# A change to a kernel

A Trainium2 kernel in Tile. Each change is traced through the code before it is run; then its result is given, and at the end why.

## The inputs

From the reference program:

~~~python
D_MODEL = 1024
BATCH = 1
SEQ = 512
DEPTH = 1
HEAD_DIM = 64
N_ATTN_HEADS = 8
N_HGRN_HEADS = 8
ATTN_WIDTH = N_ATTN_HEADS * HEAD_DIM
HGRN_WIDTH = N_HGRN_HEADS * HEAD_DIM
MIX_WIDTH = ATTN_WIDTH + HGRN_WIDTH
IN_PROJ_WIDTH = 3 * ATTN_WIDTH + 4 * HGRN_WIDTH
DILATED_CONFIGS = ((128, 1), (512, 4), (2048, 16))
ATTN_BLOCK = 128
HGRN_CHUNK = 32
N_GROUPS = 4
EXPERTS_PER_GROUP = 8
N_EXPERTS = N_GROUPS * EXPERTS_PER_GROUP
EXPERT_TOP_K = 2
D_EXPERT = 512
MOE_BLOCK = 128
EPS = 1e-6
DEPTH_2 = 2
GRID_W = 64
CTX_LEN = 256
N_EVEN = (DEPTH_2 + 1) // 2
N_ODD = DEPTH_2 // 2
D_FF = 4 * D_MODEL
N_MOD = 6
F32 = jnp.float32
MLA_HEADS = 8
MLA_NOPE = 64
MLA_ROPE = 32
MLA_V = 64
MLA_QK = MLA_NOPE + MLA_ROPE
MLA_Q_RANK = 3 * D_MODEL // 8
MLA_KV_RANK = D_MODEL // 4
ROPE_THETA = 10000.0
Q_BLOCK = 128
GLA_HEADS = 4
GLA_DK = 64
GLA_DV = 128
GLA_GATE_RANK = 16
GLA_GATE_NORM = 16.0
GLA_CHUNK = 64
GDN_HEADS = 8
GDN_DK = 64
GDN_DV = 128
GDN_CONV = 3
GDN_CHUNK = 64
def setup_inputs(seed=0):
    out = dict(first_inputs(seed))
    for name, value in second_inputs(seed + 1).items():
        if name != "x":
            out[name + "_2"] = value
    return out
def setup_inputs(seed=0):
    import zlib
    import numpy as np
    out = dict(_drawn_inputs(seed))
    spreads = {}
    factors = {'b_group': 4.838,
     'b_router': 4.939,
     'norm1_w_2': 2.678,
     'mla_q_norm_2': 8.0,
     'mla_w_uq_2': 3.189,
     'mla_kv_norm_2': 8.0,
     'gla_gate_bias_2': 8.0,
     'gla_o_norm_2': 7.632,
     'gdn_o_norm_2': 27.261,
     'norm2_w_2': 5.972}
    for name, (base, spread) in spreads.items():
        noise = np.random.default_rng([zlib.crc32(name.encode()), seed]).standard_normal(out[name].shape)
        drawn = base * np.exp(spread * noise) if base else spread * noise
        out[name] = jnp.asarray(drawn.astype(out[name].dtype))
    for name, factor in factors.items():
        out[name] = (out[name] * factor).astype(out[name].dtype)
    return out
~~~

## The kernel

This version passes the check below. Parts that the changes do not touch are left out, as marked.

~~~python
import math
from contextlib import ExitStack, contextmanager
import numpy as np
import concourse.bass as bass
import concourse.tile as tile
from concourse import mybir
F32 = mybir.dt.float32
F32R = mybir.dt.float32r
I32 = mybir.dt.int32
U32 = mybir.dt.uint32
AF = mybir.ActivationFunctionType
ALU = mybir.AluOpType
# ... lines 13 to 42 left out
def consts_moe():
# ... lines 44 to 49 left out
    c["first"] = r(np.concatenate([np.tile(8.0 - np.arange(4), 4), np.tile(8.0 - np.arange(8), 4)]))
# ... lines 51 to 86 left out
GROUPS = {"all": consts_all, "mix1": consts_mix1, "moe": consts_moe, "b2": consts_b2, "gdn": consts_gdn}
# ... lines 88 to 104 left out
class Ref:
    __slots__ = ("base", "d", "chain")
    def __init__(self, base, d, chain=()):
        self.base, self.d, self.chain = base, d, chain
    def __getitem__(self, k):
        return Ref(self.base, self.d[k], self.chain + (("__getitem__", (k,), {}),))
    def _do(self, f, a, k):
        return Ref(self.base, getattr(self.d, f)(*a, **k), self.chain + ((f, a, k),))
# ... lines 113 to 121 left out
    def real(self):
        r = self.base.make()
# ... lines 124 to 126 left out
    def region(self):
        row = self.base.row
        p0, f0 = divmod(self.d.offset, row)
        p1, f1 = p0, f0
        for st, n in self.d.ap:
            if st and st % row == 0:
                p1 += (n - 1) * (st // row)
            elif st > 0:
                f1 += (n - 1) * st
            elif st < 0:
                f0 += (n - 1) * st
        return p0, p1, f0, f1
class Base:
# ... lines 140 to 145 stand in the diff
        self.group = False
    def make(self):
        if self.t is None:
            self.t = self._make()
        return self.t
class Pool_:
    def __init__(self, rec, pool, psum=False):
        self.rec, self.pool, self.psum = rec, pool, psum
    def tile(self, shape, dtype, name=None, tag=None, bufs=1, padded_shape=None):
        k = dict(name=name, bufs=bufs)
        if tag is not None:
            k["tag"] = tag
        if padded_shape is not None:
            k["padded_shape"] = padded_shape
        row = int(np.prod(shape[1:]))
        key = (tuple(shape), dtype)
        d = self.rec.dummies.get(key)
        if d is None:
            d = self.rec.dummies[key] = self.rec.dummy.dram_tensor(f"d{len(self.rec.dummies)}", tuple(shape), dtype, kind="Internal").ap()
        tg = (id(self.pool), tag) if tag is not None else None
# ... lines 166 to 172 stand in the diff
    def __init__(self, rec, name):
        self.rec, self.name = rec, name
    def __getattr__(self, method):
        return lambda *a, **k: self.rec.call(self.name, method, a, k)
class Rec:
    ENG = ("tensor", "vector", "scalar", "gpsimd", "sync")
    def __init__(self, tc):
        import concourse.bacc as bacc
        self.tc, self.real = tc, tc.nc
        self.dummy = bacc.Bacc("TRN2", target_bir_lowering=False, num_devices=1)
        self.dummies = {}
# ... lines 184 to 189 stand in the diff
        b.t = ap
        return Ref(b, ap)
    def call(self, eng, method, a, k):
        if self.now:
            return self.emit(eng, method, a, k)
# ... lines 195 to 198 left out
        for n, v in k.items():
            if n in ("in_offset", "out_offset") and v is not None:
# ... lines 201 to 206 left out
        acc = eng == "tensor" and method == "matmul" and not (k.get("start") and k.get("stop"))
        if acc:
            out.base.group = True
        c, lat = self.cost(eng, method, a, k, out, reads)
        u = self.units[-1] if self.units else None
        if eng == "tensor" and u is not None and u.eng == "tensor" and u.key is out.base and u.cost < 3000:
            u.calls.append((eng, method, a, k))
            u.cost += c
# ... lines 215 to 221 stand in the diff
    def emit(self, eng, method, a, k):
        f = lambda v: v.real() if isinstance(v, Ref) else v
        kw = {}
        for n, v in k.items():
            if n in ("in_offset", "out_offset") and v is not None:
                v = bass.IndirectOffsetOnAxis(ap=v[0].real(), axis=v[1])
            kw[n] = f(v)
        return getattr(getattr(self.real, eng), method)(*[f(v) for v in a], **kw)
    def cost(self, eng, method, a, k, out, reads):
        n = int(np.prod(out.shape[1:])) if len(out.shape) > 1 else 1
        if eng == "tensor":
# ... lines 233 to 248 left out
        ps = out.base.psum or any(r.base.psum for r in reads)
        if eng == "vector":
# ... lines 251 to 257 left out
        if eng == "scalar":
# ... lines 259 to 264 left out
    def link(self):
        bases = []
        for u in self.units:
            u.pred, u.succ = {}, []
        for u in self.units:
            for ref, w in u.uses:
                b = ref.base
                if b.first is None:
                    b.first, b.acc = u.idx, []
                    bases.append(b)
                b.last = u.idx
                reg = ref.region()
                if b.group and u.eng == "tensor" and w:
                    reg = (reg[0], reg[1], 0, b.row)
                keep = []
                for v, r, vw in b.acc:
                    if v is not u and (w or vw) and r[0] <= reg[1] and reg[0] <= r[1] and r[2] <= reg[3] and reg[2] <= r[3]:
                        lat = 0.0 if v.eng == u.eng else (v.lat if vw else min(v.lat, LAT))
                        u.pred[v.idx] = max(u.pred.get(v.idx, 0.0), lat)
                    if not (w and v is not u and reg[0] <= r[0] and r[1] <= reg[1] and reg[2] <= r[2] and r[3] <= reg[3]):
                        keep.append((v, r, vw))
                b.acc = keep
                b.acc.append((u, reg, w))
        for u in self.units:
            u.refs = u.uses
            u.uses = {id(r.base): r.base for r, _ in u.uses if r.base.tag is not None}
            for b in u.uses.values():
                b.left += 1
# ... lines 293 to 299 stand in the diff
        U = self.units
        N = len(U)
        bases = self.link()
        tags = {}
        for b in bases:
            if b.tag is not None:
                bufs, prof = tags.setdefault(b.tag, (b.bufs, np.zeros(N + 1, np.int32)))
                prof[b.first:b.last + 1] += 1
        for t, (bufs, prof) in tags.items():
            if prof.max() > bufs:
                at = int(prof.argmax())
                names = sorted({b.name for b in bases if b.tag == t and b.first <= at <= b.last})
                raise ValueError(f"{t[1]}: {prof.max()} tiles of {bufs} in use: {names}")
        self.peak = {t[1]: (int(p.max()), n) for t, (n, p) in tags.items()}
        free = {t: [0.0] * bufs for t, (bufs, _) in tags.items()}
        eng = {e: 0.0 for e in self.ENG}
        wait = {e: [] for e in self.ENG}
        can = {e: [] for e in self.ENG}
        stuck = {t: [] for t in tags}
# ... lines 319 to 335 stand in the diff
                for t in {b.tag for b in new}:
                    k = sum(b.tag == t for b in new)
                    bufs, prof = tags[t]
                    if len(free[t]) < k or cur < u.idx and int(prof[cur:u.idx].max()) + k > bufs:
                        return None, t
                    at = max(at, heapq.nsmallest(k, free[t])[-1])
            return at, None
        while len(order) < N:
            best = None
            for e in self.ENG:
                w, c, now = wait[e], can[e], eng[e]
# ... lines 347 to 357 stand in the diff
                    p, i = heapq.heappop(c)
                    if done[i]:
                        continue
                    at, t = tiles(U[i])
                    if t is not None:
# ... lines 363 to 369 stand in the diff
                    if st <= now or len(put) >= 4:
# ... lines 371 to 376 stand in the diff
                for t in stuck:
                    for p, i in stuck[t]:
                        heapq.heappush(can[U[i].eng], (p, i))
                    stuck[t] = []
                if not any(can.values()):
                    raise ValueError("nothing can go on")
                st, t = tiles(U[cur])
                if t is not None:
                    raise ValueError(f"no tile for {U[cur].calls[0][:2]} of {t}")
                best = (max(st, eng[U[cur].eng], U[cur].ready), cur, U[cur].eng)
            st, i, e = best
            u = U[i]
            u.start = st
            end = st + u.cost
            eng[e] = end if e != "sync" else st + u.cost
            order.append(i)
            done[i] = 1
            old = cur
            for b in u.uses.values():
# ... lines 396 to 401 stand in the diff
                heapq.heappop(free[b.tag])
            while cur < N and done[cur]:
                cur += 1
            again = set()
            for b in u.uses.values():
# ... lines 407 to 412 stand in the diff
                    heapq.heappush(free[b.tag], b.end)
                    again.add(b.tag)
# ... lines 415 to 421 stand in the diff
                for _ in range(6):
                    if stuck[t]:
                        p, j = heapq.heappop(stuck[t])
                        heapq.heappush(can[U[j].eng], (p, j))
            for s, lat in u.succ:
                v = U[s]
# ... lines 428 to 434 stand in the diff
        if not self.units:
            return
        order = self.schedule()
        for i in order:
            for c in self.units[i].calls:
                self.emit(*c)
        for u in self.units:
            for ref, _ in u.refs:
                b = ref.base
                b.first, b.acc, b.group, b.left, b.end, b.live = None, [], False, 0, 0.0, False
                if not b.dram:
                    b.tag = None
        self.units = []
class Stream:
# ... lines 449 to 452 left out
    def t(self, w=None, dt=F32, name="t"):
        return self.sb.tile([P, w or self.T], dt, name=self.b.nm(name), tag="t", bufs=self.b.nt, padded_shape=[P, 512])
# ... lines 455 to 480 left out
    def mm3(self, out, ah, al, bh, bl, first, last, skip=False):
        mm = self.nc.tensor.matmul
        mm(out, ah, bh, start=first, stop=False, skip_group_check=skip)
        mm(out, ah, bl, start=False, stop=False, skip_group_check=skip)
        mm(out, al, bh, start=False, stop=last, skip_group_check=skip)
    def gemmT(self, units, xs, evict, k0=0, cols=256):
# ... lines 487 to 489 left out
        for u, W in enumerate(units):
# ... lines 491 to 493 left out
            else:
                pg = [self.pq()[:, :T] for _ in range(M)]
# ... lines 496 to 507 left out
    def gemmN(self, units, xs, evict):
        xh, xl = xs
        NB = self.T // P
        for u, W in enumerate(units):
            q = [self.pq() for _ in range(NB // 2)]
# ... lines 513 to 525 left out
    def rstds(self, groups, n, heads=1):
        nc, c, T = self.nc, self.c, self.T
        NB, G = T // P, len(groups)
        ps = self.pq()
        ind = c["ch64"] if heads == 2 else c["ones"][:, :1]
        w = NB * heads * G
        psv = ps[:, :w].rearrange("p (t g h) -> p t g h", t=NB, h=heads)
        for g, tiles in enumerate(groups):
            acc = [None, None]
            for k, x in enumerate(tiles):
                q = self.t(name="sq")
                nc.scalar.activation(q, x, AF.Square)
                i = k % 2
                if acc[i] is None:
                    acc[i] = q
                else:
                    (nc.gpsimd if i else nc.vector).tensor_add(acc[i], acc[i], q)
            acc = [a for a in acc if a is not None]
            for t in range(NB):
                for i, a in enumerate(acc):
                    nc.tensor.matmul(psv[:, t, g], a[:, t * P:(t + 1) * P], ind, start=i == 0, stop=i == len(acc) - 1)
        sm = self.sb.tile([P, 3, w], F32, name=self.b.nm("rs"), tag="rs", bufs=6, padded_shape=[P, 3, 32])
        r = self.newton(sm, ps[:, :w], n)
        rv = r.rearrange("p (t g h) -> p t g h", t=NB, h=heads)
        def spread(g):
            pb = self.pq()
            for h in range(heads):
                d = self.t(name="dg")
                nc.vector.tensor_mul(d.rearrange("p (t j) -> p t j", j=P), c["ident"][:, None, :].to_broadcast([P, NB, P]),
                                     rv[:, :, g, h:h + 1].to_broadcast([P, NB, P]))
                nc.tensor.matmul(pb[:, :T], c["ones"] if heads == 1 else c["half"][:, h * P:(h + 1) * P], d,
                                 start=h == 0, stop=h == heads - 1)
            return pb[:, :T]
        return spread
    def newton(self, sm, ss, n):
        nc = self.nc
        m, r, u = (sm[:, i] for i in range(3))
        nc.vector.tensor_scalar(m, ss, 1.0 / n, EPS, op0=ALU.mult, op1=ALU.add)
# ... lines 564 to 566 left out
        nc.vector.scalar_tensor_tensor(u, u, -0.5, r, op0=ALU.mult, op1=ALU.mult)
# ... lines 568 to 595 left out
class B:
# ... lines 597 to 603 left out
    def start(self):
        nc, tc = self.nc, self.tc
        e = self.es.enter_context
        pool = lambda name, **k: Pool_(nc, e(tc.tile_pool(name=name, bufs=1, **k)), "space" in k)
        self.cp, self.wp, self.ps = pool("cp"), pool("wp"), pool("ps", space=PSUM)
        nc.real.scalar.preload_act_table_set("natural_log_exp_and_others")
        self.c = {}
        self.consts(self.cp, "all")
        self.c["rst64"], self.c["rst64r"] = self.c["r64"][:, :512], self.c["r64"][:, 1:513]
# ... lines 613 to 627 left out
    def mixer1(self, s, out):
        nc, tc, I, c = self.nc, self.tc, self.I, self.c
        x = self.x_tiles("x", load="xT")
        self.consts(self.sb, "mix1")
        vv = s.sb.tile([P, 28], F32, name="m1vec")
        nc.sync.dma_start(vv, I["vec1"])
        g1, ga, gh_, gam = vv[:, 0:8], vv[:, 8:12], vv[:, 12:16], vv[:, 16:24]
        xs = s.norm(x, g1)
        lbt = s.sb.tile([P, 6, 4], F32, name="lbt")
        mx, e0, e1, lb, oml = (lbt[:, i] for i in range(5))
        nc.vector.tensor_max(mx, gam[:, 0:4], gam[:, 4:8])
        nc.vector.tensor_sub(e0, gam[:, 0:4], mx)
        nc.vector.tensor_sub(e1, gam[:, 4:8], mx)
        nc.scalar.activation(lbt[:, 1:3], lbt[:, 1:3], AF.Exp)
        nc.vector.tensor_add(mx, e0, e1)
        nc.vector.reciprocal(mx, mx)
        nc.vector.tensor_mul(lb, e0, mx)
        nc.vector.tensor_mul(oml, e1, mx)
        W = I["w_in"]
        hT, iN = s.blk(12, name="hT"), [s.t(512, name="iN") for _ in range(4)]
        s.gemmT([W[u] for u in range(6, 12)], xs, lambda m, p: (
            nc.vector.tensor_scalar(hT[m], p, -80.0, None, op0=ALU.max) if 4 <= m < 8 else s.copy(hT[m], p)))
        s.gemmN([W[12], W[13]], xs, lambda u, t, p: s.copy(iN[t][:, u * 256:(u + 1) * 256], p))
        mix = [None] * 8
        qkT, vN = self.x_tiles("qk"), [s.t(512, name="vN") for _ in range(4)]
        self.hgrn(s, hT, iN, lb, oml, gh_, mix)
        s.gemmT([W[u] for u in range(0, 4)], xs, lambda m, p: s.copy(qkT[m], p))
        s.gemmN([W[4], W[5]], xs, lambda u, t, p: s.copy(vN[t][:, u * 256:(u + 1) * 256], p))
        self.attn1(s, qkT, vN, ga, mix)
        x = self.x_tiles("x", load="xT")
        mh = s.split_all(mix)
        s.gemmT([I["w_out"][u] for u in range(4)], mh, lambda m, p: nc.vector.tensor_add(x[m], x[m], p))
        out += x
    def attn1(self, s, qkT, vN, ga, mix):
        nc, tc, c = self.nc, self.tc, self.c
        ao = s.blk(4, name="ao")
        for hp in range(4):
            bias = [s.t(name="ab") for _ in range(2)]
            for a in range(2):
                h = 2 * hp + a
                nc.vector.scalar_tensor_tensor(bias[a], c["dist"], c["slope"][:, h:h + 1], c["logm"], op0=ALU.mult, op1=ALU.add)
            po = s.pq()
            for i in range(4):
                n = (i + 1) * P
                prs, pTs = [], []
                for a in range(2):
# ... lines 674 to 679 left out
                    nc.vector.tensor_tensor_reduce(pr[:, :n], ss[:, :n], bias[a][:, 512 - n:], 0.125, -3.0e38,
                                                   op0=ALU.add, op1=ALU.max, accum_out=sm[:, 0:1])
                    nc.vector.tensor_scalar(sm[:, 1:2], sm[:, 0:1], -1.0, None, op0=ALU.mult)
                    nc.scalar.activation(pr[:, :n], pr[:, :n], AF.Exp, bias=sm[:, 1:2], accum_out=sm[:, 2:3])
                    nc.vector.reciprocal(sm[:, 3:4], sm[:, 2:3])
                    nc.vector.tensor_scalar(pr[:, :n], pr[:, :n], sm[:, 3:4], None, op0=ALU.mult)
# ... lines 686 to 697 left out
        r = s.rstds([ao], 512)(0)
        for k in range(4):
            nc.vector.scalar_tensor_tensor(ao[k], ao[k], ga[:, k:k + 1], r, op0=ALU.mult, op1=ALU.mult)
            mix[k] = ao[k]
    def hgrn(self, s, hT, iN, lb, oml, gain, mix):
# ... lines 703 to 710 left out
        for p in range(4):
# ... lines 712 to 719 left out
            nc.vector.tensor_tensor_scan(b, c["rst32"], f, 0.0, ALU.mult, ALU.add)
# ... lines 721 to 732 left out
            nc.vector.scalar_tensor_tensor(ke, sn, oml[:, p:p + 1], ke, op0=ALU.mult, op1=ALU.mult)
            nc.vector.scalar_tensor_tensor(ki, sn, oml[:, p:p + 1], ki, op0=ALU.mult, op1=ALU.mult)
# ... lines 735 to 753 left out
            St = [s.t(name="S") for _ in range(2)]
# ... lines 755 to 757 left out
            for n in range(1, NCH - 1):
                nc.vector.scalar_tensor_tensor(S(n), S(n - 1), dec[:, n:n + 1], dSn(n), op0=ALU.mult, op1=ALU.add)
# ... lines 760 to 778 left out
                            nc.tensor.matmul(po[r:r + 64, n * C:(n + 1) * C], S(n - 1)[r:r + 64], q[r:r + 64, n * C:(n + 1) * C],
                                             start=False, stop=n == 4 * bk + 3)
            o = s.t(name="ho")
            nc.scalar.copy(o, po)
            rs = s.rstds([[o]], 64, heads=2)(0)
# ... lines 784 to 790 stand in the diff
    cp = b.sb
    b.consts(cp, "moe")
    gv = cp.tile([P, 8], F32, name="n2g")
    nc.sync.dma_start(gv, I["norm2_g"])
    wr = cp.tile([P, 8, 36], F32, name="wrt")
# ... lines 796 to 802 left out
    r = s.rstds([x], 1024)(0)
    h = s.blk(8, name="h2")
    for k in range(8):
        V.scalar_tensor_tensor(h[k], x[k], gv[:, k:k + 1], r, op0=ALU.mult, op1=ALU.mult)
# ... lines 807 to 810 left out
    V.tensor_scalar(lT[:36], pl[:36], br, None, op0=ALU.add)
# ... lines 812 to 815 left out
    def R(*shape, keep=False):
        n = int(np.prod(shape))
        if keep:
# ... lines 819 to 827 left out
        return a.rearrange(f"p ({' '.join(names)}) -> p {' '.join(names)}", **dict(zip(names, shape)))
# ... lines 829 to 848 left out
    f4 = c["first"][:, :16].rearrange("p (t g) -> p t g", t=4)
    f8 = c["first"][:, 16:48].rearrange("p (t j) -> p t j", t=4)
# ... lines 851 to 855 left out
    V.tensor_reduce(wg, d, AX.X, ALU.add)
# ... lines 857 to 861 left out
    V.tensor_reduce(sel, big4.rearrange("p t g j -> p t j g"), AX.X, ALU.add)
# ... lines 863 to 868 left out
    g1, g2, e2 = R(4, 1, keep=True), R(4, 1, keep=True), R(4, 1)
    V.tensor_sub(e2, m2, m1)
    nc.scalar.activation(e2, e2, AF.Exp)
    V.tensor_scalar(g1, e2, 1.0, None, op0=ALU.add)
# ... lines 873 to 891 left out
    nb, st, inc = R(32), R(32), R(32)
    cmp = R(32, 7)
    V.tensor_tensor(cmp, bc(cnt[:, :, None], [32, 7]), bc(c["th64"][:, None, :], [32, 7]), ALU.is_gt)
    V.tensor_reduce(nb, cmp, AX.X, ALU.add)
    one = R(32)
    V.memset(one, 1.0)
    V.tensor_tensor_scan(inc, one, nb, 0.0, ALU.mult, ALU.add)
    V.tensor_sub(st, inc, nb)
# ... lines 900 to 904 left out
    V.tensor_tensor(be, ib, bc(st[:, None, :], [16, 32]), ALU.is_ge)
# ... lines 906 to 908 left out
    V.tensor_reduce(bef, be, AX.X, ALU.add)
# ... lines 910 to 920 left out
    for i in range(2):
        rk, q, t1 = R(4, 1), R(4, 1), R(4, 32)
        V.tensor_mul(t1, E[i], prv)
        V.tensor_reduce(rk, t1, AX.X, ALU.add)
# ... lines 925 to 927 left out
        V.tensor_reduce(q, cm, AX.X, ALU.add)
        ps_, bl, ov = R(4, 1), R(4, 1), R(4, 1)
        V.tensor_scalar(ps_, q, 64.0, 64.0, op0=ALU.mult, op1=ALU.add)
        V.tensor_sub(ps_, rk, ps_)
        V.tensor_mul(t1, E[i], bc(st[:, None, :], [4, 32]))
        V.tensor_reduce(bl, t1, AX.X, ALU.add)
        V.tensor_scalar(ov, rk, 64.0, None, op0=ALU.is_ge)
        V.scalar_tensor_tensor(bl, bl, 1.0, q, op0=ALU.add, op1=ALU.add)
        V.tensor_mul(bl, bl, ov)
        V.tensor_scalar(bl, bl, -1.0, None, op0=ALU.add)
# ... lines 938 to 956 left out
    idx = cp.tile([P, 32], I32, name="idx")
    V.tensor_scalar(idx, ptab[:, :32], -1.0, None, op0=ALU.add)
    oix = cp.tile([P, 16, 2], I32, name="oix")
    V.tensor_scalar(oix[:64].rearrange("p b w -> p w b"), pov[:64, :32].rearrange("p (w b) -> p w b", w=2), -1.0, None, op0=ALU.add)
# ... lines 961 to 966 left out
    def expert(nq, xix, yix, wsel):
# ... lines 968 to 973 left out
        xT = [s.t(4 * n, name="xT").rearrange("p (k t) -> p k t", k=4) for _ in range(2)]
# ... lines 975 to 1003 left out
                                     start=k == 0, stop=k == 3)
        ys = m4("ys")
        for m in range(2):
            s.copy(ys[:n, m * 512:(m + 1) * 512], y[m][:n])
        nc.gpsimd.indirect_dma_start(out=yd[:, :], out_offset=(yix, 0), in_=ys[:n], in_offset=None, bounds_check=1023,
# ... lines 1009 to 1014 stand in the diff
    nv = real.values_load(nblk[0:1, 0:1].real(), min_val=0, max_val=15)
    with tc.For_i(0, nv) as i:
        et = s.small([1, 1], I32)
        nc.sync.dma_start(et, beD[bass.ds(i, 1), :])
# ... lines 1019 to 1022 left out
    nc.now = False
    real.scalar.preload_act_table_set("natural_log_exp_and_others")
    return yd, g1, g2
def combine(b, s, x, yd, g1, g2):
    nc, c = b.nc, b.c
    V = nc.vector
    z = []
    for t in range(4):
        for m in range(2):
            y = [s.t(512, name="yy") for _ in range(2)]
            for k in range(2):
                nc.sync.dma_start(y[k], yd[t * 256:(t + 1) * 256].rearrange("(p k) d -> p k d", k=2)[:, k, m * 512:(m + 1) * 512])
            V.tensor_scalar(y[0], y[0], g1[:, t], None, op0=ALU.mult)
            V.scalar_tensor_tensor(y[0], y[1], g2[:, t], y[0], op0=ALU.mult, op1=ALU.add)
            z.append(y[0])
    for k in range(8):
        p = s.pq()
        for t in range(4):
            nc.tensor.transpose(p[:, t * P:(t + 1) * P], z[2 * t + k // 4][:, k % 4 * P:(k % 4 + 1) * P], c["ident"])
        V.tensor_add(x[k], x[k], p)
class Block2:
# ... lines 1044 to 1051 left out
    def ada(self, s, l):
        nc, b = self.nc, self.b
        cp = self.cp
        if l == 0:
            cc = self.v["cc"].rearrange("p (k s) -> p k s", s=2)
            sg = cp.tile([P, 8, 2], F32, name="adasg")
            nc.scalar.activation(sg, cc, AF.Exp, scale=-1.0)
            nc.vector.tensor_scalar(sg, sg, 1.0, None, op0=ALU.add)
            nc.vector.reciprocal(sg, sg)
            self.sc = cp.tile([P, 8, 32], F32, name="adasc")
            nc.gpsimd.memset(self.sc, 0.0)
            nc.vector.tensor_mul(self.sc[:, :, :2], sg, cc)
        mod = cp.tile([P, 48, 2], F32, name=f"mod{l}")
        W = self.I["ada_w"]
        for n in range(12):
            pp = b.pq()
            for h in range(4):
                w = b.wp.tile([P, 1024], F32, name=b.nm("aw"), tag="raw", bufs=3)
                nc.sync.dma_start(w, W[l, n, h])
                for k in range(2):
                    j = 2 * (h % 2) + k
                    nc.tensor.matmul(pp[32 * j:32 * j + 32], self.sc[:, 2 * h + k], w[:, k * 512:(k + 1) * 512],
                                     start=h < 2, stop=h >= 2)
            r = s.t(512, name="ar")
            nc.scalar.copy(r, pp)
            pm = b.pq()
            for m in range(4):
                nc.tensor.matmul(pm[:, 2 * m:2 * m + 2], r[:, m * P:(m + 1) * P], self.c["adasel"], start=True, stop=True)
            bias = self.v["ada_b"][:, 48 * l + 4 * n:48 * l + 4 * n + 4]
            nc.vector.tensor_add(mod[:, 4 * n:4 * n + 4], pm[:, :8].rearrange("p (m s) -> p m s", s=2),
                                 bias[:, :, None].to_broadcast([P, 4, 2]))
        g = cp.tile([P, 2, 8, 2], F32, name=f"gain{l}")
        for i, nm in enumerate(("norm1", "norm2")):
            w = self.v[nm][:, 8 * l:8 * l + 8][:, :, None].to_broadcast([P, 8, 2])
            nc.vector.scalar_tensor_tensor(g[:, i], mod[:, 8 + 24 * i:16 + 24 * i], 1.0, w, op0=ALU.add, op1=ALU.mult)
        for st in range(2):
            q = {"g1": g[:, 0, :, st], "g2": g[:, 1, :, st]}
            for nm, o in (("s1", 0), ("gate1", 16), ("s2", 24), ("gate2", 40)):
                q[nm] = mod[:, o:o + 8, st]
            self.mods[l, st] = q
# ... lines 1092 to 1095 left out
    def add_gated(self, x, gate):
        return lambda m, p: self.nc.vector.scalar_tensor_tensor(x[m], p, gate[:, m:m + 1], x[m], op0=ALU.mult, op1=ALU.add)
    def mlp(self, s, l, st, x):
        nc, I = self.nc, self.I
        W1, W2 = I["mlp_w1"], I["mlp_w2"]
        mod = self.mods[l, st]
        xs = s.norm(x, mod["g2"], shift=mod["s2"])
        NP = s.parts
        n = 32 // NP
        k4 = n // 4
        def down(hf, hs):
            return s.gemmT([W2[l, u, hf * k4:(hf + 1) * k4] for u in range(4)], hs, self.add_gated(x, mod["gate2"]))
        last = None
        for hf in range(NP):
            hh, hl = s.blk(n, F32R, "hh"), s.blk(n, F32R, "hl")
            def ev(m, p):
                r = s.t(name="rl")
                nc.scalar.activation(r, p, AF.Relu)
                nc.gpsimd.tensor_mul(r, r, r)
                s.split(hh[m], hl[m], r)
            s.gemmT([W1[l, u] for u in range(hf * n // 2, (hf + 1) * n // 2)], xs, ev)
            if last is not None:
                down(*last)
            last = hf, (hh, hl)
        down(*last)
    def even(self, s, x, st, keep):
        nc, tc, I = self.nc, self.tc, self.I
        NB = s.T // P
        mod = self.mods[0, st]
        W = I["even_w_in"]
        xs = s.norm(x, mod["g1"], shift=mod["s1"])
        cqk = s.blk(6, name="cqk")
        s.gemmT([W[u] for u in range(3)], xs, lambda m, p: s.copy(cqk[m], p))
        gqk = s.blk(4, name="gqk")
        s.gemmT([W[u] for u in range(3, 5)], xs, lambda m, p: s.copy(gqk[m], p))
        gv = [s.t(512, name="gv") for _ in range(NB)]
        s.gemmN([W[7], W[8]], xs, lambda u, t, p: s.copy(gv[t][:, u * 256:(u + 1) * 256], p))
        gg = s.blk(4, name="gg")
        s.gemmT([W[u] for u in range(5, 7)], xs, lambda m, p: s.copy(gg[m], p))
        kx = s.t(name="kx")
        nc.gpsimd.tensor_copy(kx[:96], cqk[5][:96])
        ao, go = [None] * 4, [None] * 4
        init, final = None, None
        stt = s.t(512, name="gst").rearrange("p (z v) -> p z v", z=4)
        if st:
            keep["k"] = nc.dram(tc.dram_tile([P, 8, 256], F32, name="keepk"))
            keep["v"] = nc.dram(tc.dram_tile([P, 2, 512], F32, name="keepv"))
            keep["s"] = nc.dram(tc.dram_tile([P, 4, P], F32, name="keeps"))
            final = stt
        else:
            nc.sync.dma_start(stt, keep["s"][:, :, :])
            init = stt
        gla = self.gla(s, gqk, gv, gg, kx, init, final, go)
        gla
        if st:
            nc.sync.dma_start(keep["s"][:, :, :], stt)
        self.mla(s, cqk, kx, ao, st, keep)
        xs = s.split_all(ao + go)
        s.gemmT([I["even_w_out"][u] for u in range(4)], xs, self.add_gated(x, mod["gate1"]))
    def mla(self, s, cqk, kx, ao, st, keep):
# ... lines 1156 to 1159 left out
        sc = 96 ** -0.5
# ... lines 1161 to 1180 left out
        for grp in range(2):
# ... lines 1182 to 1203 left out
            for j in range(2):
                hp = 2 * grp + j
                for hf in range(T // 256):
# ... lines 1207 to 1210 left out
                    for a in range(2):
# ... lines 1212 to 1227 left out
                        V.tensor_scalar(m, m, -sc, None, op0=ALU.mult)
# ... lines 1229 to 1231 left out
                        for i in range(2):
                            nc.scalar.activation(pbv[:, i], s2v[:, i], AF.Exp, bias=m[:, i:i + 1], scale=sc,
                                                 accum_out=r[:, i:i + 1])
                        if lat:
                            for i in range(2):
                                pa.append(s.t(512, name="pa"))
                                nc.scalar.activation(pa[i], ss[i], AF.Exp, bias=m[:, i:i + 1], scale=sc,
# ... lines 1239 to 1242 left out
                        for i in range(2 if lat else 0):
                            V.tensor_scalar(pa[i], pa[i], r[:, i:i + 1], None, op0=ALU.mult)
                        pr.append([(pa[i], pbv[:, i]) if lat else (pbv[:, i],) for i in range(2)])
                    blocks = [(0, kb, vN[kb]) for kb in range(NB)]
                    if lat:
                        blocks += [(1, kb, vc[kb]) for kb in range(2)]
                    for n, (part, kb, vv) in enumerate(blocks):
                        tp = s.pq()
                        for a in range(2):
                            for i in range(2):
                                PE.transpose(tp[:, (2 * a + i) * P:(2 * a + i + 1) * P], pr[a][i][part][:, kb * P:(kb + 1) * P],
# ... lines 1254 to 1261 left out
    def gla(self, s, gqk, gv, gg, kx, init, final, go):
# ... lines 1263 to 1266 left out
        for p in range(2):
            po = [s.pq() for _ in range(2)]
            for z in range(2):
# ... lines 1270 to 1275 left out
                V.tensor_scalar(b, pz[:, :T], bias, 0.0, op0=ALU.add, op1=ALU.min)
# ... lines 1277 to 1279 left out
                if z == 0:
                    V.tensor_tensor_scan(b, c["rst64"][:, :T], t, 0.0, ALU.mult, ALU.add)
                else:
                    V.tensor_tensor_scan(b[:, ::-1], c["rst64r"][:, :T][:, ::-1], t[:, ::-1], 0.0, ALU.mult, ALU.add)
# ... lines 1284 to 1295 left out
                V.scalar_tensor_tensor(qd, gqk[p], 0.125, qd, op0=ALU.mult, op1=ALU.mult)
# ... lines 1297 to 1302 left out
                dS = [s.pq() for _ in range(2)]
# ... lines 1304 to 1310 left out
                St = [s.t(512, name="gS") for _ in range(NC // 4)]
                S = lambda n: St[n // 4][:, (n % 4) * P:(n % 4 + 1) * P]
                order = list(range(NC)) if z == 0 else list(range(NC - 1, -1, -1))
                if init is None:
# ... lines 1315 to 1317 left out
                for i, n in enumerate(order):
                    if i + 1 < NC:
                        out = S(order[i + 1])
                    elif final is not None:
                        out = final[:, 2 * z + p]
                    else:
                        break
                    V.scalar_tensor_tensor(out, S(n), dec[:, n:n + 1], dS[n % 2][:, n // 2 * P:(n // 2 + 1) * P],
                                           op0=ALU.mult, op1=ALU.add)
# ... lines 1327 to 1350 left out
            rs = s.rstds([[o[0]], [o[1]]], 128)
            for h in range(2):
                hh = 2 * p + h
                V.scalar_tensor_tensor(o[h], o[h], v["glan"], rs(h), op0=ALU.mult, op1=ALU.mult)
                self.silu(s, gg[hh])
                V.tensor_mul(o[h], o[h], gg[hh])
    def conv(self, y, p, i):
        nc = self.nc
        w = [self.v["conv"][:, 16 * t + i:16 * t + i + 1] for t in range(3)]
# ... lines 1360 to 1366 stand in the diff
        full = st == 0
        mod = self.mods[1, st]
        W = I["gdn_w_in"]
        xs = s.norm(x, mod["g1"], shift=mod["s1"])
        lab = s.t(name="lab")
        def ev_ab(m, p):
# ... lines 1373 to 1375 left out
            V.tensor_scalar(u[:64], p[:64], sg, bs, op0=ALU.mult, op1=ALU.add)
            nc.scalar.activation(t[:64], t[:64], AF.Exp, scale=-1.0)
            nc.scalar.activation(t[:64], t[:64], AF.Ln, bias=1.0)
            V.scalar_tensor_tensor(t[:64], u[:64], 0.0, t[:64], op0=ALU.max, op1=ALU.add)
            na = s.small([64, 1])
            nc.scalar.activation(na, v["alog"][:64], AF.Exp)
            V.tensor_scalar(lab[:64], t[:64], na, -1.0, op0=ALU.mult, op1=ALU.mult)
# ... lines 1383 to 1388 left out
        la, beta, g, keg, bg, _ = (gt[:, i] for i in range(6))
        ptv = pt[:, :NB * 64].rearrange("p (t e) -> p t e", e=64)
        V.tensor_copy(la, ptv[:, :, :16])
        nc.scalar.activation(beta, ptv[:, :, 32:48], AF.Exp)
# ... lines 1393 to 1403 left out
        V.tensor_mul(bg, beta, g)
# ... lines 1405 to 1419 left out
        rs = s.rstds([[t] for t in kT], 1, heads=2)
        for m in range(4):
            V.tensor_mul(kT[m], kT[m], rs(m))
        kN = [s.t(512, name="kN") for _ in range(NB)]
# ... lines 1424 to 1456 left out
        def inverse(bk, d):
# ... lines 1458 to 1465 left out
            nc.gpsimd.tensor_mul(A, A, b3(beta[:, bk, 8 * d:8 * d + 8]))
# ... lines 1467 to 1488 left out
        vd = nc.dram(self.tc.dram_tile([NB, P, 1024], F32, name=f"gdnv{st}"))
        gd_ = nc.dram(self.tc.dram_tile([8, P, 512], F32, name="gdng")) if full else None
        def queries():
# ... lines 1492 to 1494 left out
            rs = s.rstds([[t] for t in qT], 1, heads=2)
            for m in range(4):
                V.scalar_tensor_tensor(qT[m], qT[m], 0.125, rs(m), op0=ALU.mult, op1=ALU.mult)
# ... lines 1498 to 1511 left out
        def gates():
            for u in range(8, 12):
                gg = [s.t(name="gg") for _ in range(2)]
                s.gemmT([W[u]], xs, lambda m, p: s.copy(gg[m], p))
                for m in range(2):
                    sg = s.t(name="sg")
                    s.sigm(sg, gg[m])
                    V.scalar_tensor_tensor(gg[m], gg[m], v["gdnn"], sg, op0=ALU.mult, op1=ALU.mult)
                    nc.sync.dma_start(gd_.rearrange("n p (h i) -> p h n i", i=64)[:, 2 * (u - 8) + m], gg[m].rearrange("p (n i) -> p n i", i=64))
        if full:
            qT, QK = s.blk(4, name="qT"), []
            queries()
            values()
# ... lines 1525 to 1530 stand in the diff
                nc.sync.dma_start(S[j], sd[:, 4 * j:4 * j + 4])
            else:
                nc.gpsimd.memset(S[j], 0.0)
        qx = qkx = o = None
        if full:
            gT = [s.t(name="gT") for _ in range(2)]
            V.tensor_tensor_scan(gT[0][:16], c["rst64"][:16, :T], lab[:16], 0.0, ALU.mult, ALU.add)
            V.tensor_tensor_scan(gT[1][:16, ::-1], c["rst64r"][:16, :T][:, ::-1], lab[:16, ::-1], 0.0, ALU.mult, ALU.add)
            hs = [s.t(512, name="hs").rearrange("p (q h j) -> p q h j", q=4, h=2) for _ in range(2)]
# ... lines 1540 to 1542 left out
            qx, qkx = ([[s.t(512, name="qx").rearrange("p (h i) -> p h i", i=P) for _ in range(2)] for _ in range(2)] for _ in range(2))
# ... lines 1544 to 1547 left out
            o = [t3("o") for _ in range(NC)]
        def operands(m, d):
# ... lines 1550 to 1558 left out
            for j in range(2):
# ... lines 1560 to 1562 left out
                V.tensor_mul(av, av, b3(beta[:, bd, 8 * d + 4 * j:8 * d + 4 * j + 4], P))
# ... lines 1564 to 1591 left out
        def outputs(n):
            if n == NB - 1 or xs[0][0] is None:
                for i in range(2):
                    if xs[i][0] is None:
# ... lines 1596 to 1615 left out
        def steps():
            nonlocal S
            for m in range(NB):
                U = [operands(m, d) for d in range(2)]
                for e in range(2):
# ... lines 1621 to 1626 left out
                    for h in range(8):
                        for d in range(2):
                            TT, vb, kbg, ke = U[d]
                            PE.matmul(pw[hd[d], h * 64:(h + 1) * 64], kbg[rw[d], h], TT[rw[d], h], start=True, stop=True)
                    V.tensor_copy(flat(wT), pw)
                    for j in range(2):
                        pu = s.pq()
                        for i in range(4):
                            for d in range(2):
                                TT, vb, kbg, ke = U[d]
# ... lines 1637 to 1641 left out
                    for j in range(2):
# ... lines 1643 to 1651 left out
                        if not (full and last):
                            ps = s.pq()
                            for i in range(4):
                                for d in range(2):
                                    PE.matmul(ps[hd[d], i * P:(i + 1) * P], U[d][3][rw[d], 4 * j + i], uv[rw[d], i], start=True, stop=True)
# ... lines 1657 to 1675 left out
        if not full:
            for j in range(2):
                nc.sync.dma_start(sd[:, 4 * j:4 * j + 4], S[j])
            return
        s.gemmT([I["gdn_w_out"][u] for u in range(4)], xs, self.add_gated(x, mod["gate1"]))
_V = [("norm1", 16), ("norm2", 16), ("qn", 3), ("kvn", 2), ("gbias", 4), ("glan", 1), ("gdnn", 1), ("final", 8), ("normf", 8),
# ... lines 1682 to 1708 left out
def prep2(inp):
# ... lines 1710 to 1716 left out
    v["glan"], v["gdnn"], v["final"] = fm(g("gla_o_norm")[0]), fm(g("gdn_o_norm")[0]), fm(g("final_norm"))
    v["normf"] = fm(np.asarray(inp["norm_f_g"]))
# ... lines 1719 to 1734 left out
    r["ctxT"] = np.ascontiguousarray(g("ctx")[0].T.reshape(8, P, 256).transpose(1, 0, 2))
# ... lines 1736 to 1752 left out
    ab = np.zeros((1024, P), np.float32)
    ab[:, :16], ab[:, 32:48] = w[:, 3072:3088], w[:, 3088:3104]
    r["gdn_w_ab"] = wtile(ab, cols=P)[0]
    r["gdn_w_out"] = wtile(g("gdn_w_out")[0])
    return r
# ... lines 1758 to 1763 stand in the diff
        sd = nc.dram(tc.dram_tile([P, 8, P], F32, name="gdnS"))
        keep, x = {}, []
        xc = b.x_tiles("xc", b.cp, 256, "ctxT")
# ... lines 1767 to 1796 stand in the diff
    r.update(prep1(inp))
    r.update(prep_moe(inp))
    r.update(prep2(inp))
    return {k: np.ascontiguousarray(np.asarray(v, dtype=np.float32)) for k, v in r.items()}
def kernel(**inputs):
# ... lines 1802 to 1814 left out
~~~

## The check

Each version is built for the chip and then run in the instruction-level simulator with its race detector on. The run must end, and the outputs must be finite and agree with the reference within bounds. A version can fail by a data race, a semaphore race, a deadlock, NaN or inf, wrong values, a read of memory that it has not written, or a refusal by the build. The simulator fills memory that was never written with NaN and refuses most reads of bytes that still belong to an earlier tile. Tile gives a tile its slot at its first write; tiles of one tag take their slots in the order in which the code first writes them, while other ready work may be reordered; a deadlock over slots is found when the kernel is built.

## Change 1, to the kernel above

~~~diff
--- before.py
+++ after.py
@@ -140,6 +140,7 @@
     def __init__(self, make, row, tag=None, bufs=0, psum=False, dram=False, name=""):
         self._make, self.row, self.tag, self.bufs, self.psum, self.dram, self.name = make, row, tag, bufs, psum, dram, name
         self.t = None
+        self.cap = name.rstrip("0123456789")
         self.first = self.last = None
         self.left, self.start, self.end, self.live = 0, 0.0, 0.0, False
         self.acc = []
@@ -166,7 +167,7 @@
         b = Base(lambda: self.pool.tile(list(shape), dtype, **k), row, tg, bufs, self.psum, name=name)
         return Ref(b, d)
 class Unit:
-    __slots__ = ("eng", "calls", "cost", "lat", "pred", "succ", "uses", "prio", "npred", "ready", "start", "key", "idx", "refs")
+    __slots__ = ("eng", "calls", "cost", "lat", "pred", "succ", "uses", "prio", "npred", "ready", "start", "key", "idx", "refs", "ph", "rank")
 LAT = 200.0
 DMA_LAT = 2000.0
 class Eng:
@@ -184,6 +185,7 @@
         for e in self.ENG:
             setattr(self, e, Eng(self, e))
         self.units, self.bases = [], []
+        self.phase, self.rank, self.beta, self.caps = None, 0, 1.0, {}
         self.now = False
     def dram(self, ap):
         b = Base(None, 1 << 60, dram=True)
@@ -215,7 +217,7 @@
         else:
             u = Unit()
             u.eng, u.calls, u.cost, u.lat = eng, [(eng, method, a, k)], c, lat
-            u.key, u.idx = out.base, len(self.units)
+            u.key, u.idx, u.ph, u.rank = out.base, len(self.units), self.phase, self.rank
             u.uses = []
             self.units.append(u)
         u.uses += [(r, False) for r in reads] + [(w, True) for w in writes]
@@ -293,7 +295,12 @@
             for v, lat in u.pred.items():
                 self.units[v].succ.append((u.idx, lat))
         for u in reversed(self.units):
-            u.prio = u.cost + max([lat + self.units[s].prio for s, lat in u.succ], default=0.0)
+            u.prio = u.cost + max([lat + self.units[s].prio for s, lat in u.succ if self.units[s].rank == u.rank], default=0.0)
+        seq = 0.0
+        for u in self.units:
+            if u.eng == "tensor":
+                seq += u.cost
+            u.prio = (u.rank, seq - self.beta * u.prio)
         return bases
     def schedule(self):
         import heapq
@@ -319,17 +326,20 @@
         done = bytearray(N)
         order = []
         held = set()
+        caps = dict(self.caps)
         cur = 0
         for u in U:
             u.npred, u.ready = len(u.pred), 0.0
             if not u.npred:
-                heapq.heappush(wait[u.eng], (0.0, -u.prio, u.idx))
+                heapq.heappush(wait[u.eng], (0.0, u.prio, u.idx))
         def tiles(u):
             at = max([b.start for b in u.uses.values() if b.live], default=0.0)
             new = [b for b in u.uses.values() if not b.live]
             for b in new:
                 bufs, prof = tags[b.tag]
                 if cur < b.first and int(prof[cur:b.first].max()) >= bufs or not free[b.tag]:
+                    return None, b.tag
+                if b.cap in caps and caps[b.cap] <= 0 and cur < b.first:
                     return None, b.tag
                 at = max(at, free[b.tag][0])
             if len(new) > 1:
@@ -347,11 +357,6 @@
                 while w and w[0][0] <= now:
                     _, p, i = heapq.heappop(w)
                     heapq.heappush(c, (p, i))
-                if not c and w:
-                    now = w[0][0]
-                    while w and w[0][0] <= now:
-                        _, p, i = heapq.heappop(w)
-                        heapq.heappush(c, (p, i))
                 put = []
                 pick = None
                 while c:
@@ -363,7 +368,7 @@
                         heapq.heappush(stuck[t], (p, i))
                         held.add(i)
                         continue
-                    st = max(now, at, U[i].ready)
+                    st = max(now, at)
                     put.append((p, i))
                     if pick is None or st < pick[0] - 1.0:
                         pick = (st, i)
@@ -371,6 +376,15 @@
                         break
                 for x in put:
                     heapq.heappush(c, x)
+                while pick is None and w:
+                    r, p, i = heapq.heappop(w)
+                    at, t = tiles(U[i])
+                    if t is not None:
+                        heapq.heappush(stuck[t], (p, i))
+                        held.add(i)
+                        continue
+                    pick = (max(r, at), i)
+                    heapq.heappush(c, (p, i))
                 if pick is not None and (best is None or pick[0] < best[0]):
                     best = (pick[0], pick[1], e)
             if best is None:
@@ -396,6 +410,8 @@
                 if b.live:
                     continue
                 b.live, b.start = True, st
+                if b.cap in caps:
+                    caps[b.cap] -= 1
                 _, prof = tags[b.tag]
                 if cur < b.first:
                     prof[cur:b.first] += 1
@@ -407,6 +423,8 @@
                 b.left -= 1
                 b.end = max(b.end, end + (u.lat if e == "sync" else LAT))
                 if b.left == 0:
+                    if b.cap in caps:
+                        caps[b.cap] += 1
                     _, prof = tags[b.tag]
                     if cur <= b.last:
                         prof[cur:b.last + 1] -= 1
@@ -415,7 +433,7 @@
             if cur != old:
                 if cur in held:
                     held.discard(cur)
-                    heapq.heappush(can[U[cur].eng], (-U[cur].prio, cur))
+                    heapq.heappush(can[U[cur].eng], (U[cur].prio, cur))
                 if cur // 16 != old // 16:
                     again |= set(stuck)
             for t in again:
@@ -428,7 +446,7 @@
                 v.ready = max(v.ready, end + lat)
                 v.npred -= 1
                 if not v.npred:
-                    heapq.heappush(wait[v.eng], (v.ready, -v.prio, s))
+                    heapq.heappush(wait[v.eng], (v.ready, v.prio, s))
         self.length = max(u.start + u.cost for u in U)
         return sorted(order, key=lambda i: (U[i].start, i))
     def flush(self):
@@ -784,7 +802,7 @@
             nc.vector.scalar_tensor_tensor(o, o, gain[:, p:p + 1], rs, op0=ALU.mult, op1=ALU.mult)
             nc.gpsimd.tensor_mul(o, o, g)
             mix[4 + p] = o
-def moe(b, s, x):
+def moe(b, s, x, fill):
     nc, tc, c, I = b.nc, b.tc, b.c, b.I
     T = 512
     V = nc.vector
@@ -1009,6 +1027,7 @@
                                      oob_is_err=False)
     for j in range(16):
         expert(2, idx[:, j:j + 1], idx[:, 16 + j:17 + j], lambda W, q, ch: W[2 * j + q, ch])
+    fill()
     nc.flush()
     nc.now = True
     real = nc.real
@@ -1360,7 +1379,7 @@
         nc.scalar.activation(y, p, AF.Copy, scale=w[1])
         nc.vector.scalar_tensor_tensor(y[:, 1:], p[:, :-1], w[0], y[:, 1:], op0=ALU.mult, op1=ALU.add)
         nc.vector.scalar_tensor_tensor(y[:, :-1], p[:, 1:], w[2], y[:, :-1], op0=ALU.mult, op1=ALU.add)
-    def odd(self, s, x, st, sd):
+    def odd(self, s, x, st, sd, before=None):
         nc, c, I, v = self.nc, self.c, self.I, self.v
         V, PE = nc.vector, nc.tensor
         T, NB, NC = s.T, s.T // P, s.T // 64
@@ -1525,6 +1544,8 @@
             gates()
         else:
             values()
+        if before is not None:
+            before()
         S = [s.t(512, name="S").rearrange("p (h v) -> p h v", v=P) for _ in range(2)]
         for j in range(2):
             if full:
@@ -1758,6 +1779,12 @@
 def program(tc, I, out):
     b = B(tc, I, {})
     nc = b.nc
+    def part(name, rank, f, *a, **k):
+        old = nc.phase, nc.rank
+        nc.phase, nc.rank = name, rank
+        r = f(*a, **k)
+        nc.phase, nc.rank = old
+        return r
     with b.es:
         b.start()
         bb = Block2(b)
@@ -1767,30 +1794,36 @@
         with tc.tile_pool(name="pA", bufs=1) as pool:
             b.sb, b.nt = Pool_(nc, pool), 53
             s, sc = Stream(b, 512), Stream(b, 256)
-            b.mixer1(s, x)
-            bb.ada(s, 0)
-            bb.ada(s, 1)
-            bb.even(sc, xc, 1, keep)
-            y = moe(b, s, x)
+            part("mix1", 0, b.mixer1, s, x)
+            def fill():
+                part("ada0", 10, bb.ada, s, 0)
+                part("evenC", 11, bb.even, sc, xc, 1, keep)
+                part("ada1", 12, bb.ada, s, 1)
+            y = part("moe", 1, moe, b, s, x, fill)
         with tc.tile_pool(name="pB", bufs=1) as pool:
             b.sb, b.nt = Pool_(nc, pool), 60
             b.consts(b.sb, "gdn")
             s, sc = Stream(b, 512), Stream(b, 256)
-            combine(b, s, x, *y)
-            r = s.rstds([x], 1024)(0)
-            for k in range(8):
-                nc.vector.scalar_tensor_tensor(x[k], x[k], bb.v["normf"][:, k:k + 1], r, op0=ALU.mult, op1=ALU.mult)
-            bb.even(s, x, 0, keep)
-            bb.mlp(sc, 0, 1, xc)
-            bb.mlp(s, 0, 0, x)
-            bb.odd(sc, xc, 1, sd)
-            bb.odd(s, x, 0, sd)
-            bb.mlp(s, 1, 0, x)
-            r = s.rstds([x], 1024)(0)
-            for k in range(8):
-                y = s.t(name="y")
-                nc.vector.scalar_tensor_tensor(y, x[k], bb.v["final"][:, k:k + 1], r, op0=ALU.mult, op1=ALU.mult)
-                nc.sync.dma_start(out[:, k], y)
+            def start():
+                combine(b, s, x, *y)
+                r = s.rstds([x], 1024)(0)
+                for k in range(8):
+                    nc.vector.scalar_tensor_tensor(x[k], x[k], bb.v["normf"][:, k:k + 1], r, op0=ALU.mult, op1=ALU.mult)
+            def ctx():
+                part("mlpC", 10, bb.mlp, sc, 0, 1, xc)
+                part("oddC", 11, bb.odd, sc, xc, 1, sd)
+            def end():
+                r = s.rstds([x], 1024)(0)
+                for k in range(8):
+                    y = s.t(name="y")
+                    nc.vector.scalar_tensor_tensor(y, x[k], bb.v["final"][:, k:k + 1], r, op0=ALU.mult, op1=ALU.mult)
+                    nc.sync.dma_start(out[:, k], y)
+            part("comb", 0, start)
+            part("evenL", 1, bb.even, s, x, 0, keep)
+            part("mlp0", 2, bb.mlp, s, 0, 0, x)
+            part("oddL", 3, bb.odd, s, x, 0, sd, ctx)
+            part("mlp1", 20, bb.mlp, s, 1, 0, x)
+            part("end", 21, end)
             nc.flush()
 def arrays(inp):
     r = {"const_" + g: v for g, (v, _) in PACKED.items()}
~~~

### Trace

1. The diff, hunk by hunk.
- `Base` gains `cap`, taken from the tile name. `Unit` gains slots `ph` and `rank`.
- `Rec` gains `phase`, `rank`, `beta=1.0` and `caps={}`. `call` stamps each unit with phase and rank.
- `link` limits the critical path to successors of equal rank, then turns `prio` into the tuple `(rank, seq - beta*prio)`.
- `schedule` copies `caps`, and heap entries use `u.prio` with no minus sign. `tiles` gains a cap test.
- The block that advanced `now` to the first waiting time is removed. `st = max(now, at, U[i].ready)` becomes `st = max(now, at)`. A new loop draws from `w` when nothing was picked.
- Cap counters go down at first use and up at release.
- `moe` takes `fill`, called after the 16 calls of `expert` and before the flush. `odd` takes `before`, called before its `S` loads.
- `program` wraps the phases with ranks, moves both `ada` calls and the context `even` into `fill`, and moves the context `mlp` and `odd` into `before`.

2. Names and types. Is a tuple added to a number anywhere? In the reversed loop `u.prio` is a float throughout, since the second loop runs only after it ends. Pushes have the forms `(0.0, u.prio, u.idx)` and `(U[cur].prio, cur)`, and pops `_, p, i` and `p, i` match. The smallest tuple now means the lowest rank, which agrees with the dropped minus. This closes.

3. Caps. `self.caps` is `{}` and no printed line fills it, so `b.cap in caps` is false everywhere. The three cap blocks do nothing.

4. Recorded order in `pA`. `fill` calls `ada` for layer 0 (makes `self.sc` and `mods[0, *]`), then context `even` (reads `mods[0, 1]`, makes `keep`), then `ada` for layer 1 (reads `self.sc`). All are recorded before `nc.flush()` in `moe`. `keep` is read only by `even` with `st=0` in `pB`. Every producer is recorded before its reader, so this closes.

5. Recorded order in `pB`. Latent `odd` reads `sd` in `nc.sync.dma_start(S[j], sd[:, 4 * j:4 * j + 4])`. `before()` stands ahead of it and records context `odd`, which stores `S[j]` to `sd`. `mods[1, 1]` exists from `fill`. The DRAM base is shared, so `link` makes an edge. The order closes.

6. Tiles of tag "t" in `pB`. Context `mlp` and `odd` now sit inside the life of latent `odd`'s tiles, against 60 slots. The guard is `if prof.max() > bufs: raise ValueError`. The bodies of `blk` and much of `odd` are left out, so the total cannot be formed and nothing is concluded from it.

7. The selection loop. For engine `e`, `w, c, now = wait[e], can[e], eng[e]`. Entries of `w` with ready time at most `now` move to `c`. For such an entry, dropping `ready` from `st` is harmless. Does every entry of `c` satisfy that bound?

8. The new loop runs when `c` gave nothing: `r, p, i = heapq.heappop(w)`, then `pick = (max(r, at), i)` and `heapq.heappush(c, (p, i))`. Here `r > now`, because smaller ones were already moved. The unit now sits in `c` with its ready time above `now`, and its `r` is gone from the heap. The stuck branch does the same: `(p, i)` goes to `stuck[t]` and returns later to `can`, without `r`.

9. First trip by hand. All engines stand at 0. Sync issues constant and vector loads. Suppose a load starts at 100 and costs 50. Its consumer on vector gets `v.ready = end + lat` = 150 + 2000 = 2150, with `DMA_LAT = 2000.0`. The vector row has empty `c`, so `pick = (2150, i)`, and `i` is pushed to `c`. The sync row has its next load at 150. The test `pick[0] < best[0]` gives best to sync at 150.

10. Next trip. For vector, `eng` is still 0. `c` holds `i`, so `st = max(now, at)` = `max(0, at)`. If the loaded tile has no tag, it is not in `u.uses`, since `link` keeps only bases with `r.base.tag is not None`, and `at` is not raised by it. So `st = 0`, and it beats sync. `u.start = st` records 0.

11. Does anything restore the order afterwards? `npred` only guarantees that the predecessor was scheduled before, not that it has a smaller start. `order.append(i)` has the right order, but the return is `sorted(order, key=lambda i: (U[i].start, i))`. The load has start 100 and its reader start 0, so the reader sorts first. `flush` emits `for i in order`, and the builder derives dependencies from emission order. The reader is emitted ahead of the write, with no wait for it.

12. Could tile bookkeeping protect all real cases? For a tagged live tile, `at` is at least `b.start`, the start of its first user. A single writer then ties with the reader, and the index breaks the tie correctly. New slots wait for `b.end`, so slot reuse stays in order. Two cases stay open: untagged tiles, and a later write to a tile already live.

13. Untagged case in the code: `vv = s.sb.tile([P, 28], F32, name="m1vec")` has `tag=None`, and so does `lbt`. `nc.sync.dma_start(vv, I["vec1"])` is followed by `nc.vector.tensor_max(mx, gam[:, 0:4], gam[:, 4:8])`. Loads precede `vv` on sync, so the load's start is above 0. Vector's own earliest work also depends on loads and is itself pulled forward. The same shape is met by `gv` in `moe`.

14. Tagged case: in `attn1`, `sm[:, 1:2]` is written by vector after `sm[:, 0:1]`, then ScalarE reads it as `bias=sm[:, 1:2]`. The tile's `b.start` is at or before the first write, so the Exp may be given a start before the negation. Its bias column would be unwritten in that emission order. Whether `sm` is tagged is in left-out lines; either way `at` does not cover the second write.

15. How often does step 8 leave a unit in `c`? Whenever an engine is idle and another has any earlier pick. With 2000 of DMA latency and a sync queue holding many loads, this arises at once and throughout. It does not depend on chip timing, since the schedule is computed at trace time. The Trainium skill (SBUF and DMA pages) gives no ordering that could save a read: a DMA's data is known landed only by its full semaphore, and a reader emitted first has no such wait.

16. Weighing. The ranks, caps and moved phases close on data order; slot pressure in `pB` cannot be decided. The loss of `ready` for units left in `can` gives starts earlier than their producers' starts, and the sort then emits readers before writers. The earliest victims are consumers of freshly loaded untagged tiles, so a read of bytes never written is met first. NaN or stale in-place values would be later forms of the same fault. The forecast is a failure by reading unwritten memory.

Verdict before the run: it reads memory that it has not written, or goes out of bounds (chance of passing: 12 in 100).

### Result

The version read memory that it had not written, or went out of bounds.

~~~text
RuntimeError: Attempt to read data for sbuf tensor m1vec_143 (id: 28) accessed memory that's uninitialized
~~~

## Trying a fix

Steps 8 to 11 and 13 find it: `m1vec_143` is the untagged `vv`, whose reader left in `can` loses its load's ready time through `st = max(now, at)`. Restoring `U[i].ready` there covers units drawn from `w` and units returned from `stuck` alike.

~~~diff
--- before.py
+++ after.py
@@ -369,5 +369,5 @@
                         held.add(i)
                         continue
-                    st = max(now, at)
+                    st = max(now, at, U[i].ready)
                     put.append((p, i))
                     if pick is None or st < pick[0] - 1.0:
~~~

Every start now lies at or after each predecessor's end, and ties in the sort fall to the index, so no reader is emitted before its writer. The fallback through `cur` already counts `ready`. The ranks and the moved phases stay. The risk is a second fault behind this one. Chance of passing: 72 in 100.

The patched version passed the check.

The run confirms the restored term and, since the patch leaves the recorded order alone, that the tile counts fit; it was not run on a chip. The patch cures the fault; it takes back one line of the change and keeps the rest. A unit kept in `c` with a later `ready` stops the draw from `w`, so a unit pushed to `w` with an earlier time can be passed over. That concerns order, not correctness.

## Why change 1 failed

The rule comes from the code: `flush` emits in the order of `(U[i].start, i)`, and Tile builds its dependencies from the access history in that emission order. So no unit may be given a start below that of any unit in its `pred`, be it an earlier writer or an earlier reader of bytes that the unit overwrites. Before the change `U[i].ready` stood in `st` and kept this for every entry of `c`. On a chip (not run) the reader would have no wait on a later-emitted load and would use whatever bytes were there.

The trace in hindsight. The forecast of a failure was right, and steps 8 to 11 decided it, with step 13 naming the tensor. The 2150 of step 9 assumes that a load's `lat` is `DMA_LAT`, which lies in left-out lines of `cost`; any positive latency serves. Steps 6 and 14, and step 13 where it says what runs ahead of the load of `vv` and of its reader, rest on left-out lines, and step 15's "at once and throughout" is a guess about frequency. The failing run settles that the untagged case occurs. The `sm` case of step 14 is not shown by any run, and the restored `ready` term removes it in the patched version. That the failing run reached the simulator already settles step 6: `prof` is first filled from the recorded order, which the patch leaves alone, so the `pB` tiles fit. The caps of step 3 stay untested, since `caps` is empty.

To carry over. When a list scheduler sorts its output by computed start times, check that every path that moves a unit between its heaps keeps the unit's ready time in the start. Test this with a buffer that the slot bookkeeping does not track, such as an untagged tile filled by a DMA.
